# A change to a kernel

A Trainium2 kernel in Tile for eight cores. Each change is traced through the code before it is run; then its result is given, and at the end why.

## The inputs

From the reference program:

~~~python
D_MODEL = 1024
BATCH = 1
SEQ = 256
DEPTH = 2
GRID_W = 64
CTX_LEN = 256
RET_HEADS = 4
RET_QK_HEAD = 128
RET_V_HEAD = 256
RET_QK_WIDTH = RET_HEADS * RET_QK_HEAD
RET_V_WIDTH = RET_HEADS * RET_V_HEAD
CONV_WIDTH = 1024
CONV_TAPS = 3
D_FF = 2816
CHUNK = 128
N_MOD = 9
ROPE_BASE = 10000.0
NORM_EPS = 1e-6
IN_SECTIONS = (RET_QK_WIDTH, RET_V_WIDTH, RET_QK_WIDTH, RET_V_WIDTH, CONV_WIDTH, CONV_WIDTH, CONV_WIDTH, D_MODEL, D_MODEL)
IN_WIDTH = 2 * RET_QK_WIDTH + 2 * RET_V_WIDTH + 3 * CONV_WIDTH + 2 * D_MODEL
KV_WIDTH = RET_QK_WIDTH + RET_V_WIDTH
kernel_name = "hybrid_retention_shortconv_macaron_dit"
_drawn_inputs = setup_float32
def setup_float32(seed: int = 0) -> dict:
    key = jax.random.key(0)
    ks = jax.random.split(key, 20)
    def nrm(k, shape, scale=1.0):
        return jax.random.normal(k, shape, jnp.float32) * scale
    base_decay = jnp.log1p(-jnp.power(2.0, -5.0 - jnp.arange(RET_HEADS, dtype=jnp.float32)))
    return {
        "x": nrm(ks[0], (BATCH, SEQ, D_MODEL)),
        "c": nrm(ks[1], (BATCH, D_MODEL)),
        "ctx": nrm(ks[2], (BATCH, CTX_LEN, D_MODEL)),
        "c_ctx": nrm(ks[3], (D_MODEL,)),
        "norm_w": 1.0 + nrm(ks[4], (DEPTH, 3, D_MODEL), 0.05),
        "w_mod": nrm(ks[5], (DEPTH, D_MODEL, N_MOD * D_MODEL), 0.3 * D_MODEL ** -0.5),
        "b_mod": nrm(ks[6], (DEPTH, N_MOD * D_MODEL), 0.02),
        "ffn1_w_up": nrm(ks[7], (DEPTH, D_MODEL, 2 * D_FF), D_MODEL ** -0.5),
        "ffn1_w_down": nrm(ks[8], (DEPTH, D_FF, D_MODEL), D_FF ** -0.5),
        "w_in": nrm(ks[9], (DEPTH, D_MODEL, IN_WIDTH), D_MODEL ** -0.5),
        "ret_log_decay": base_decay[None, None, :] * (1.0 + nrm(ks[10], (DEPTH, 2, RET_HEADS), 0.05)),
        "conv_w": nrm(ks[11], (DEPTH, CONV_TAPS, CONV_WIDTH), CONV_TAPS ** -0.5),
        "w_ret_out": nrm(ks[12], (DEPTH, RET_V_WIDTH, D_MODEL), RET_V_WIDTH ** -0.5),
        "w_conv_out": nrm(ks[13], (DEPTH, CONV_WIDTH, D_MODEL), CONV_WIDTH ** -0.5),
        "w_out": nrm(ks[14], (DEPTH, D_MODEL, D_MODEL), D_MODEL ** -0.5),
        "ffn2_w_up": nrm(ks[15], (DEPTH, D_MODEL, 2 * D_FF), D_MODEL ** -0.5),
        "ffn2_w_down": nrm(ks[16], (DEPTH, D_FF, D_MODEL), D_FF ** -0.5),
        "final_norm_w": 1.0 + nrm(ks[17], (D_MODEL,), 0.05),
    }
def setup_float32(seed=0):
    import zlib
    import numpy as np
    out = dict(_drawn_inputs(seed))
    spreads = {}
    factors = {'c_ctx': 3.007, 'norm_w': 2.982}
    for name, (base, spread) in spreads.items():
        noise = np.random.default_rng([zlib.crc32(name.encode()), seed]).standard_normal(out[name].shape)
        drawn = base * np.exp(spread * noise) if base else spread * noise
        out[name] = __import__('jax').numpy.asarray(drawn.astype(out[name].dtype))
    for name, factor in factors.items():
        out[name] = (out[name] * factor).astype(out[name].dtype)
    return out
def setup_inputs():
    return {k: jnp.asarray(v).astype(jnp.bfloat16) for k, v in setup_float32(0).items()}
~~~

## The kernel

This version passes the check below.

~~~python
import math
import numpy as np
import concourse.bass as bass
from concourse import mybir
from concourse.kernels.custom_comms import mesh
BF = mybir.dt.bfloat16
F32 = mybir.dt.float32
I32 = mybir.dt.int32
ACT = mybir.ActivationFunctionType
OP = mybir.AluOpType
G8 = [list(range(8))]
P, KT, T, TS = 128, 8, 256, 32
FF = 352
EPS = 1e-6
KSZ = (128, 128, 96)
K4 = ((0, 2), (2, 4), (4, 6), (6, 8))
K8 = tuple((k, k + 1) for k in range(8))
K5 = ((0, 2), (2, 3), (3, 5), (5, 6), (6, 8))
def input_shard_spec():
    ax = ("core_a", "core_b", "hbm")
    return {"x": (None, ax, None), "ctx": (None, ax, None)}
def rope_tables():
    n_freq = 32
    inv = (10000.0 ** (-np.arange(n_freq, dtype=np.float32) / n_freq)).astype(np.float32)
    tok = np.arange(256)
    cos = np.zeros((128, 256), np.float32)
    sin = np.zeros((128, 256), np.float32)
    for blk, pos in ((0, tok // 64), (64, tok % 64)):
        ang = pos[None, :].astype(np.float32) * inv[:, None]
        cos[blk:blk + 32] = np.cos(ang)
        cos[blk + 32:blk + 64] = np.cos(ang)
        sin[blk:blk + 32] = -np.sin(ang)
        sin[blk + 32:blk + 64] = np.sin(ang)
    return cos, sin
def rel_tables():
    j = np.arange(128)[:, None, None]
    rf = np.zeros((2, 128, 4, 128), np.float32)
    rb = np.zeros((2, 128, 4, 128), np.float32)
    mf = np.zeros((2, 128, 4, 128), np.float32)
    mb = np.zeros((2, 128, 4, 128), np.float32)
    for half in range(2):
        i = half * 128 + np.arange(128)[None, None, :]
        jt = np.arange(2)[None, :, None]
        key = jt * 128 + j
        rf[half, :, 0:2] = i + 256 - key
        rb[half, :, 0:2] = 256 - i + key
        mf[half, :, 0:2] = 1.0
        mb[half, :, 0:2] = 1.0
        rf[half, :, 2:4] = np.maximum(i - key, 0)
        rb[half, :, 2:4] = np.maximum(key - i, 0)
        mf[half, :, 2:4] = (i >= key)
        mb[half, :, 2:4] = (key >= i)
    return np.concatenate([rf, rb], 2).reshape(2, 128, 1024), np.concatenate([mf[:, :, 2:], mb[:, :, 2:]], 2).reshape(2, 128, 512)
def kernel(tc, ins, outs):
    nc = tc.nc
    out = outs[0]
    cos_np, sin_np = rope_tables()
    rel_np, msk_np = rel_tables()
    rot_np = np.stack([np.concatenate([cos_np, sin_np, cos_np[:, a:a + 128], sin_np[:, a:a + 128]], 1) for a in (0, 128)])
    rot_d = nc.inline_tensor(rot_np, name="rot_tab")
    rel_d = nc.inline_tensor(np.concatenate([rel_np, msk_np], 2).astype(np.float16), name="rel_tab")
    import ml_dtypes
    eps_hi = float(np.float32(EPS).astype(ml_dtypes.bfloat16))
    eps_lo = float(np.float32(EPS - eps_hi).astype(ml_dtypes.bfloat16))
    perm = np.zeros((128, 128), np.float32)
    for p in range(128):
        perm[p ^ 32, p] = 1.0
    cst = np.concatenate([np.eye(128, dtype=np.float32), perm], 1).astype(ml_dtypes.bfloat16)
    cst_d = nc.inline_tensor(cst, name="cst_tab")
    import contextlib
    with contextlib.ExitStack() as es:
        wp = es.enter_context(tc.sbuf_pool(name="wp", bufs=1))
        cp = es.enter_context(tc.sbuf_pool(name="cp", bufs=1))
        ap = es.enter_context(tc.sbuf_pool(name="ap", bufs=2))
        pA = es.enter_context(tc.psum_pool(name="pA", bufs=5))
        pB = es.enter_context(tc.psum_pool(name="pB", bufs=2))
        es.enter_context(tc.manual_schedule(engines={mybir.EngineType.PE, mybir.EngineType.DVE, mybir.EngineType.Activation}))
        sp_pid = nc.sync.partition_id()
        dv_pid = nc.vector.partition_id()
        sp_h = nc.sync.snap(sp_pid // 2)
        sp_half = nc.sync.snap(sp_pid % 2)
        def ld(dst, src):
            nc.sync.dma_start(out=dst, in_=src)
        warm = cp.tile([128, 8], F32, name="warm")
        nc.vector.memset(warm[:], 0.0)
        cc = cp.tile([18, 128], BF, name="cc")
        ld(cc[0:8, :], ins["c"][0].rearrange("(k p) -> k p", p=128))
        ld(cc[8:16, :], ins["c_ctx"][:].rearrange("(k p) -> k p", p=128))
        bm = [ins["b_mod"][l].rearrange("(t p) -> t p", p=128) for l in range(2)]
        ld(cc[16:18, :], bm[0][bass.ds(sp_pid * 2, 2), :])
        cst_t = cp.tile([128, 256], BF, name="cst_t")
        nc.scalar.dma_start(out=cst_t[:], in_=cst_d[:, :])
        ident = cst_t[:, 0:128]
        permt = cst_t[:, 128:256]
        xin = {}
        for s, nm in (("x", "x"), ("c", "ctx")):
            xin[s] = ap.tile([32, 1024], BF, name="xin_" + s, tag="b4", bufs=8)
            nc.scalar.dma_start(out=xin[s][:], in_=ins[nm][0])
        nc.scalar.activation(warm[:], warm[:], ACT.Silu)
        rot = cp.tile([128, 768], F32, name="rot")
        cos_k, sin_k, cos_q, sin_q = rot[:, 0:256], rot[:, 256:512], rot[:, 512:640], rot[:, 640:768]
        wmA = wp.tile([128, 8, 256], BF, name="wmA", tag="wd", bufs=2)
        wm0 = ins["w_mod"][0].rearrange("(k p) m -> p k m", p=128)
        wm1 = ins["w_mod"][1].rearrange("(k p) m -> p k m", p=128)
        for k in range(0, 8, 4):
            ld(wmA[:, k:k + 4], wm0[:, k:k + 4, bass.ds(sp_pid * 256, 256)])
        st = cp.tile([78, 128], BF, name="st")
        ld(st[0:48, :], ins["norm_w"].rearrange("l i (k p) -> (l i k) p", p=128))
        ld(st[48:56, :], ins["final_norm_w"].rearrange("(k p) -> k p", p=128))
        ld(st[56:62, :], ins["conv_w"].rearrange("l t c -> (l t) c")[:, bass.ds(sp_pid * 128, 128)])
        ld(st[62:69, :], bm[0][bass.ds(sp_pid * 7 + 16, 7), :])
        ld(st[69:78, :], bm[1][bass.ds(sp_pid * 9, 9), :])
        rmt = ap.tile([128, 1536], mybir.dt.float16, name="rmt", tag="b4", bufs=8)
        lgb = cp.tile([128, 4], BF, name="lgb")
        W = {}
        def load_up(l, f):
            wu = wp.tile([128, 2, 8, FF], BF, name="wu", tag="wu", bufs=2)
            src = ins["ffn%d_w_up" % f][l].rearrange("(k p) m -> p k m", p=128)
            for a, b in (K5 if (l, f) == (0, 1) else K8):
                for ab in range(2):
                    ld(wu[:, ab, a:b], src[:, a:b, bass.ds(sp_pid * FF + ab * 2816, FF)])
            W["u", l, f] = wu
        def load_down(l, f):
            wd = wp.tile([128, 3, 1024], BF, name="wd", tag="wd", bufs=2)
            src = ins["ffn%d_w_down" % f][l]
            z = 512 if (l, f) == (0, 1) else 256
            for k in range(3):
                for a in range(0, 1024, z):
                    ld(wd[0:KSZ[k], k, a:a + z], src[bass.ds(sp_pid * FF + k * 128, KSZ[k]), a:a + z])
            W["d", l, f] = wd
        def load_mix(l):
            KM = K8 if l else K5
            src = ins["w_in"][l].rearrange("(k p) m -> p k m", p=128)
            wk = wp.tile([128, 8, 128], BF, name="wk", tag="wk", bufs=2)
            wv = wp.tile([128, 8, 256], BF, name="wv", tag="wv", bufs=2)
            wq = wp.tile([128, 8, 128], BF, name="wq", tag="wq", bufs=2)
            wg = wp.tile([128, 8, 256], BF, name="wg", tag="wg", bufs=2)
            wc = wp.tile([128, 5, 8, 128], BF, name="wc", tag="wc", bufs=2)
            for a, b in KM:
                ld(wk[:, a:b], src[:, a:b, bass.ds(sp_h * 128, 128)])
            for a, b in KM:
                ld(wq[:, a:b], src[:, a:b, bass.ds(sp_h * 128 + 1536, 128)])
            for a, b in KM:
                ld(wv[:, a:b], src[:, a:b, bass.ds(sp_h * 256 + 512, 256)])
            for c in (1, 2, 0):
                for a, b in KM:
                    ld(wc[:, c, a:b], src[:, a:b, bass.ds(sp_pid * 128 + 3072 + c * 1024, 128)])
            for a, b in KM:
                ld(wg[:, a:b], src[:, a:b, bass.ds(sp_h * 256 + 2048, 256)])
            for c in (3, 4):
                for a, b in KM:
                    ld(wc[:, c, a:b], src[:, a:b, bass.ds(sp_pid * 128 + 3072 + c * 1024, 128)])
            wro = wp.tile([128, 8, 128], BF, name="wro", tag="wro", bufs=2)
            wco = wp.tile([128, 8, 128], BF, name="wco", tag="wco", bufs=2)
            for t, n in ((wro, "w_ret_out"), (wco, "w_conv_out")):
                s2 = ins[n][l].rearrange("(k p) m -> p k m", p=128)
                for a, b in KM:
                    ld(t[:, a:b], s2[:, a:b, bass.ds(sp_pid * 128, 128)])
            wo = wp.tile([128, 1024], BF, name="wo", tag="wo", bufs=2)
            for a in (0, 512):
                ld(wo[:, a:a + 512], ins["w_out"][l][bass.ds(sp_pid * 128, 128), a:a + 512])
            W["m", l] = (wk, wv, wq, wg, wc, wro, wco, wo)
        def load_mod(wsrc, n, base):
            w = wp.tile([128, 8, 1152], BF, name="wmB", tag="wmB", bufs=1)
            h = n * 128 // (2 if n == 7 else 3)
            for k in range(8):
                for a in range(0, n * 128, h):
                    ld(w[:, k, a:a + h], wsrc[:, k, bass.ds(sp_pid * (n * 128) + (base + a), h)])
            return w
        load_up(0, 1)
        lsrc = ins["ret_log_decay"].rearrange("l d h -> (l d) h")[:, bass.ds(sp_h, 1)]
        ld(lgb[:].unsqueeze(2), lsrc.partition_broadcast(128))
        for a in range(3):
            ld(rmt[:, a * 512:(a + 1) * 512], rel_d[bass.ds(sp_half, 1), :, a * 512:(a + 1) * 512].rearrange("a p f -> p (a f)"))
        load_down(0, 1)
        wmB = load_mod(wm0, 7, 2048)
        for a in range(3):
            ld(rot[:, a * 256:(a + 1) * 256], rot_d[bass.ds(sp_half, 1), :, a * 256:(a + 1) * 256].rearrange("a p f -> p (a f)"))
        clk = {"t": 0.0}
        def mm(o, w, m, start, stop, n):
            nc.tensor.matmul(o, w, m, start=start, stop=stop)
            clk["t"] += max(n, 64) / 1950.0
        def acc(o, w, y, n, kk=8):
            for k in range(kk):
                mm(o, w(k), y(k), k == 0, k == kk - 1, n)
        pd = pB.tile([128, 512], F32, name="pd", tag="pm", bufs=1)
        wfill = cp.tile([128, 448], BF, name="wfill")
        nc.vector.memset(wfill[:], 0.0)
        turn = {"x": 0, "c": 0}
        def strm(s):
            turn[s] ^= 1
            return s + str(turn[s])
        ones = cp.tile([128, 128], BF, name="ones")
        nc.vector.memset(ones[:], 1.0 / 1024.0)
        ones2 = cp.tile([128, 128], BF, name="ones2")
        nc.vector.memset(ones2[:], 1.0 / 256.0)
        one2 = cp.tile([2, 128], BF, name="one2")
        nc.vector.memset(one2[:], 1.0)
        epsr = cp.tile([2, 128], BF, name="epsr")
        nc.vector.memset(epsr[0:2, :], eps_lo)
        nc.vector.memset(epsr[0:1, :], eps_hi)
        pt = pB.tile([128, 18], BF, name="pt", tag="pb")
        nc.tensor.transpose(pt[:], cc[:], cst_t[0:18, 0:18])
        cT = cp.tile([128, 8, 2], BF, name="cT")
        nc.scalar.activation(cT[:], pt[:, 0:16].rearrange("p (c k) -> p k c", c=2), ACT.Silu)
        vecA = cp.tile([128, 2], F32, name="vecA")
        nc.vector.tensor_copy(vecA[:], pt[:, 16:18])
        xr = {}
        for s in ("x", "c"):
            px = pB.tile([128, 8, 32], BF, name="px", tag="pb")
            for k in range(8):
                nc.tensor.transpose(px[:, k, :], xin[s][:, k * 128:(k + 1) * 128], cst_t[0:32, 0:32])
            xr[s] = cp.tile([128, 8, 32], F32, name="xr_" + s)
            nc.vector.tensor_copy(xr[s][:], px[:])
        def mods(wt, n, bias, name):
            ps = pd[:, 448:448 + n * 2].rearrange("p (t c) -> p t c", c=2)
            for t in range(n):
                for k in range(8):
                    mm(ps[:, t, :], wt[:, k, t * 128:(t + 1) * 128], cT[:, k, :], k == 0, k == 7, 2)
                if t % 3 == 2 and n > 2:
                    yield U(0.0)
            sd = cp.tile([128, n * 2], F32, name="sd_" + name)
            nc.vector.tensor_tensor(sd[:].rearrange("p (t c) -> p t c", c=2), ps, bias.unsqueeze(2).to_broadcast([128, n, 2]), OP.add)
            rv = cp.tile([128, 8, n * 2], F32, name="rv_" + name)
            mesh.tile_mesh_allgather_device(tc, rv[:], sd[:], "R p f -> S p R f", replica_groups=G8, stream="m")
            MV[name] = rv[:].rearrange("p r (t c) -> p (r t) c", c=2)
        MV = {}
        AB = {}
        def derive(l, i, s, mv, base):
            ci = 0 if s == "x" else 1
            sh = mv[:, base:base + 8, ci]
            sc = mv[:, base + 8:base + 16, ci]
            A = cp.tile([128, 8], F32, name="A_%d%d%s" % (l, i, s))
            w = vec[:, (l * 3 + i) * 8:(l * 3 + i) * 8 + 8]
            nc.vector.scalar_tensor_tensor(A[:], sc, 1.0, w, OP.add, OP.mult)
            AB[l, i, s] = (A, sh)
        GT = {}
        def derive_gate(l, i, s, mv, base):
            ci = 0 if s == "x" else 1
            g = cp.tile([128, 8], F32, name="G_%d%d%s" % (l, i, s))
            nc.vector.tensor_scalar(g[:], mv[:, base:base + 8, ci], 0.5, None, OP.mult)
            GT[l, i, s] = g
        def bc_f(a):
            return a.unsqueeze(2).to_broadcast([128, 8, 32])
        def rsqrt(dst, x, n):
            y = ap.tile([128, 128], F32, name="rqy", tag="rqy", bufs=2)
            nc.vector.tensor_scalar(y[:, 0:n].bitcast(I32), x.bitcast(I32), -0.5, float(0x5F375A86), OP.mult, OP.add)
            t = ap.tile([128, 128], F32, name="rqt", tag="rqt", bufs=2)
            for it in range(2):
                nc.vector.scalar_tensor_tensor(t[:, 0:n], x, -0.5, y[:, 0:n], OP.mult, OP.mult)
                nc.vector.tensor_tensor(t[:, 0:n], t[:, 0:n], y[:, 0:n], OP.mult)
                nc.vector.scalar_tensor_tensor(dst if it == 1 else y[:, 0:n], t[:, 0:n], 1.5, y[:, 0:n], OP.add, OP.mult)
        def norm_send(s, A, B, send):
            sq = ap.tile([128, 8, 32], BF, name="sq", tag="sq")
            nc.scalar.activation(sq[:], xr[s][:], ACT.Square)
            xa = ap.tile([128, 8, 32], F32, name="xa", tag="xa_" + s, bufs=1)
            nc.vector.tensor_tensor(xa[:], xr[s][:], bc_f(A), OP.mult)
            yield V(L_SQ)
            ps = pB.tile([128, 32], F32, name="psn", tag="pb")
            for k in range(8):
                mm(ps[:], ones[:], sq[:, k, :], k == 0, False, 32)
            mm(ps[:], one2[:], epsr[:, 0:32], False, True, 32)
            rs = ap.tile([128, 32], F32, name="rs", tag="rs")
            rsqrt(rs[:], ps[:], 32)
            rb = rs[:].unsqueeze(1).to_broadcast([128, 8, 32])
            if B is None:
                nc.vector.tensor_tensor(send, xa[:], rb, OP.mult)
            else:
                nc.vector.tensor_tensor(xa[:], xa[:], rb, OP.mult)
                nc.vector.tensor_tensor(send, xa[:], bc_f(B), OP.add)
        class U(float):
            level = 1
        class V(U):
            level = 0
        L_SQ, L_NORM, L_A2A, L_ACT = 1.4, 5.8, 4.2, 1.1
        Y = {}
        def startup_norm(pt2):
            ps = pB.tile([128, 64], F32, name="psn", tag="pb")
            for j, s in enumerate(("x", "c")):
                sq = ap.tile([128, 8, 32], BF, name="sq", tag="sq")
                nc.scalar.activation(sq[:], xr[s][:], ACT.Square)
                for k in range(8):
                    mm(ps[:, j * 32:(j + 1) * 32], ones[:], sq[:, k, :], k == 0, False, 32)
                mm(ps[:, j * 32:(j + 1) * 32], one2[:], epsr[:, 0:32], False, True, 32)
            nc.tensor.transpose(pt2[:], st[:], cst_t[0:78, 0:78])
            rs = ap.tile([128, 64], F32, name="rs2", tag="rs2", bufs=1)
            rsqrt(rs[:], ps[:], 64)
            return rs
        def startup_send(s, rs):
            derive(0, 0, s, MV["a"], 0)
            A, B = AB[0, 0, s]
            xa = ap.tile([128, 8, 32], F32, name="xa", tag="xa_" + s, bufs=1)
            nc.vector.tensor_tensor(xa[:], xr[s][:], rs.unsqueeze(1).to_broadcast([128, 8, 32]), OP.mult)
            sd = ap.tile([128, 256], BF, name="ysend", tag="ysend")
            nc.vector.tensor_tensor(xa[:], xa[:], bc_f(A[:]), OP.mult)
            nc.vector.tensor_tensor(sd[:].rearrange("p (k t) -> p k t", k=8), xa[:], bc_f(B), OP.add)
            yb = ap.tile([128, 8, 256], BF, name="yb", tag="b4", bufs=8)
            mesh.tile_mesh_allgather_device(tc, yb[:], sd[:], "R p f -> S p R f", replica_groups=G8, stream=strm(s))
            Y[s] = yb[:].rearrange("p r (k t) -> p r k t", k=8)
        def masks():
            lg = cp.tile([128, 4], F32, name="lg")
            nc.vector.tensor_copy(lg[:], lgb[:])
            lns = cp.tile([128, 1], F32, name="lns")
            nc.vector.memset(lns[:], -0.5 * math.log(128.0))
            for l in range(2):
                e = [ap.tile([128, 512], F32, name="dexp%d" % d, tag="mg", bufs=2) for d in range(2)]
                for d in range(2):
                    nc.scalar.activation(e[d][:], rmt[:, d * 512:(d + 1) * 512], ACT.Exp, scale=lg[:, 2 * l + d:2 * l + d + 1], bias=lns[:])
                    nc.vector.tensor_tensor(e[d][:, 256:512], e[d][:, 256:512], rmt[:, 1024 + d * 256:1280 + d * 256], OP.mult)
                dm = cp.tile([128, 512], F32, name="DM%d" % l)
                nc.vector.tensor_tensor(dm[:], e[0][:], e[1][:], OP.add)
                DM.append(dm)
            nc.scalar.activation(warm[:], warm[:], ACT.Silu)
        def norm_gather(s, l, i):
            A, B = AB[l, i, s]
            sd = ap.tile([128, 256], BF, name="ysend", tag="ysend")
            yield from norm_send(s, A[:], B, sd[:].rearrange("p (k t) -> p k t", k=8))
            yb = ap.tile([128, 8, 256], BF, name="yb", tag="b4", bufs=8)
            mesh.tile_mesh_allgather_device(tc, yb[:], sd[:], "R p f -> S p R f", replica_groups=G8, stream=strm(s))
            Y[s] = yb[:].rearrange("p r (k t) -> p r k t", k=8)
            yield L_NORM
        def reduce_update(s, ds, late_gate):
            ar = ap.tile([128, 8, 256], BF, name="ar", tag="b4", bufs=8)
            mesh.tile_mesh_alltoall_device(tc, ar[:], ds[:], replica_groups=G8, stream=strm(s))
            yield V(L_A2A)
            if late_gate is not None:
                yield ("ev", "mod0")
            ps = pB.tile([128, 256], F32, name="pssum", tag="pb")
            acc(ps[:], lambda r: ident, lambda r: ar[:, r, :], 256)
            psv = ps[:].rearrange("p (k t) -> p k t", k=8)
            if late_gate is not None:
                tmp = ap.tile([128, 8, 32], F32, name="tmpu", tag="e1", bufs=8)
                nc.vector.tensor_tensor(tmp[:], psv, bc_f(late_gate()), OP.mult)
                nc.vector.tensor_tensor(xr[s][:], xr[s][:], tmp[:], OP.add)
            else:
                nc.vector.tensor_tensor(xr[s][:], xr[s][:], psv, OP.add)
        def evac_rows(ds, q, ps, gate):
            dst = ds[:].rearrange("p s (m t) -> p s m t", t=32)
            src = ps[:].rearrange("p (m s t) -> p s m t", m=2, s=8)
            if gate is None:
                (nc.scalar.copy if q < 3 else nc.vector.tensor_copy)(dst[:, :, 2 * q:2 * q + 2, :], src)
                return
            for j in range(2):
                m = 2 * q + j
                if q == 3 and j == 0:
                    nc.vector.tensor_scalar(dst[:, :, m, :], src[:, :, j, :], gate[:, m:m + 1], None, OP.mult)
                else:
                    nc.scalar.activation(dst[:, :, m, :], src[:, :, j, :], ACT.Copy, scale=gate[:, m:m + 1])
        def full(ps):
            return ps.rearrange("p (r t) -> p r t", r=8)
        def ffn(s, l, f):
            i = 0 if f == 1 else 2
            y = Y[s]
            wu, wd = W["u", l, f], W["d", l, f]
            hh = ap.tile([128, 3, 256], BF, name="hh", tag="hh")
            for m in range(3):
                z = KSZ[m]
                ps = pA.tile([128, 512], F32, name="psup", tag="pa")
                for ab in range(2):
                    acc(full(ps[0:z, ab * 256:(ab + 1) * 256]), lambda k: wu[:, ab, k, m * 128:m * 128 + z], lambda k: y[:, :, k, :], 256)
                sa = ap.tile([128, 256], F32, name="sa", tag="e1", bufs=8)
                nc.scalar.activation(sa[0:z], ps[0:z, 0:256], ACT.Silu)
                nc.vector.tensor_tensor(hh[0:z, m], sa[0:z], ps[0:z, 256:512], OP.mult)
                yield U(L_ACT) if m == 2 else 0.0
            late = l == 0 and f == 1
            gate = None if late else GT[l, i, s]
            ds = ap.tile([128, 8, 256], BF, name="ds", tag="b4", bufs=8)
            for q in range(4):
                ps = pA.tile([128, 512], F32, name="psdn", tag="pa")
                for j in range(2):
                    mt = 2 * q + j
                    acc(ps[:, j * 256:(j + 1) * 256], lambda k: wd[0:KSZ[k], k, mt * 128:(mt + 1) * 128], lambda k: hh[0:KSZ[k], k], 256, kk=3)
                evac_rows(ds, q, ps, gate)
                if q < 3:
                    yield U(0.0)
            yield from reduce_update(s, ds, (lambda: GT[l, i, s][:]) if late else None)
        KV = {}
        def rope(dst, tb, cos, sin, n):
            pr = pB.tile([128, 256], F32, name="prope", tag="pb")
            mm(pr[:, 0:n], permt, tb, True, True, n)
            t1 = ap.tile([128, 256], F32, name="rt1", tag="e1", bufs=8)
            nc.vector.tensor_tensor(t1[:, 0:n], tb, cos, OP.mult)
            t2 = ap.tile([128, 256], F32, name="rt2", tag="e1", bufs=8)
            nc.vector.tensor_tensor(t2[:, 0:n], pr[:, 0:n], sin, OP.mult)
            nc.vector.tensor_tensor(dst, t1[:, 0:n], t2[:, 0:n], OP.add)
        def proj_k(s, l):
            wk = W["m", l][0]
            y = Y[s]
            ps = pA.tile([128, 512], F32, name="psk", tag="pa")
            acc(full(ps[:, 0:256]), lambda k: wk[:, k], lambda k: y[:, :, k, :], 256)
            kT = ap.tile([128, 256], BF, name="kT", tag="kT_" + s, bufs=1)
            if s == "x":
                kb = ap.tile([128, 256], BF, name="kb", tag="e1", bufs=8)
                nc.scalar.copy(kb[:], ps[:, 0:256])
                return kT, kb
            nc.scalar.copy(kT[:], ps[:, 0:256])
            return kT, None
        def proj_v(s, l):
            wv = W["m", l][1]
            y = Y[s]
            ps = pA.tile([128, 512], F32, name="psv", tag="pa")
            for dt in range(2):
                acc(full(ps[:, dt * 256:(dt + 1) * 256]), lambda k: wv[:, k, dt * 128:(dt + 1) * 128], lambda k: y[:, :, k, :], 256)
            vT = ap.tile([128, 2, 256], BF, name="vT", tag="e1", bufs=8)
            nc.scalar.copy(vT[:].rearrange("p a b -> p (a b)"), ps[:])
            return vT
        def flip_v(s, vT):
            vv = ap.tile([128, 2, 256], BF, name="vv", tag="vv_" + s, bufs=1)
            pv = pB.tile([128, 512], BF, name="pv", tag="pb")
            for tt in range(2):
                for dt in range(2):
                    nc.tensor.transpose(pv[:, tt * 256 + dt * 128:tt * 256 + (dt + 1) * 128], vT[:, dt, tt * 128:(tt + 1) * 128], ident)
                    clk["t"] += 0.07
            nc.scalar.copy(vv[:].rearrange("p a b -> p (a b)"), pv[:])
            return vv
        def ctx_kv(l):
            kT, _ = proj_k("c", l)
            vT = proj_v("c", l)
            yield L_ACT
            KV["c", l] = (kT, flip_v("c", vT))
            EV["kv", l] = clk["t"] + 1.0
        def mixer(s, l):
            y = Y[s]
            wk, wv, wq, wg, wc, wro, wco, wo = W["m", l]
            yh = ap.tile([128, 4, 8, 32], BF, name="yh", tag="yh", bufs=1)
            yf = y.rearrange("p r k t -> p r (k t)")
            nc.vector.tensor_copy(yh[:].rearrange("p r k t -> p r (k t)"), yf[:, bass.ds((dv_pid % 2) * 4, 4), :])
            kT, kb = proj_k(s, l)
            yield 0.0
            vT = proj_v(s, l)
            yield 0.0
            ps = pA.tile([128, 512], F32, name="psq", tag="pa")
            acc(ps[:, 0:128].rearrange("p (r t) -> p r t", r=4), lambda k: wq[:, k], lambda k: yh[:, :, k, :], 128)
            qT = ap.tile([128, 128], BF, name="qT", tag="qT")
            if s == "x":
                rope(kT[:], kb[:], cos_k, sin_k, 256)
                qb = ap.tile([128, 128], BF, name="qb", tag="qb")
                nc.scalar.copy(qb[:], ps[:, 0:128])
            else:
                nc.scalar.copy(qT[:], ps[:, 0:128])
            yield 0.0
            vv = flip_v(s, vT)
            KV[s, l] = (kT, vv)
            if s == "c":
                EV["kv", l] = clk["t"] + 1.0
            psc = pA.tile([128, 512], F32, name="psc", tag="pa")
            for j, c in enumerate((1, 2)):
                acc(full(psc[:, j * 256:(j + 1) * 256]), lambda k: wc[:, c, k], lambda k: y[:, :, k, :], 256)
            if s == "x":
                rope(qT[:], qb[:], cos_q, sin_q, 128)
            cs = ap.tile([128, 256], F32, name="cs", tag="e1", bufs=8)
            nc.scalar.copy(cs[:], psc[:, 0:256])
            u = ap.tile([128, 258], F32, name="u", tag="e1", bufs=8)
            nc.vector.memset(u[:, 0:1], 0.0)
            nc.vector.memset(u[:, 257:258], 0.0)
            nc.vector.tensor_tensor(u[:, 1:257], cs[:], psc[:, 256:512], OP.mult)
            cw = [vec[:, 56 + l * 3 + t:57 + l * 3 + t] for t in range(3)]
            cy = ap.tile([128, 256], F32, name="cy", tag="e1", bufs=8)
            nc.vector.tensor_scalar(cy[:], u[:, 0:256], cw[0], None, OP.mult)
            nc.vector.scalar_tensor_tensor(cy[:], u[:, 1:257], cw[1], cy[:], OP.mult, OP.add)
            nc.vector.scalar_tensor_tensor(cy[:], u[:, 2:258], cw[2], cy[:], OP.mult, OP.add)
            yield 0.0
            psb = pA.tile([128, 512], F32, name="psb", tag="pa")
            acc(full(psb[:, 0:256]), lambda k: wc[:, 0, k], lambda k: y[:, :, k, :], 256)
            csd = ap.tile([128, 256], BF, name="csd", tag="csd")
            nc.vector.tensor_tensor(csd[:], cy[:], psb[:, 0:256], OP.mult)
            cv = ap.tile([128, 8, 256], BF, name="cv", tag="b4", bufs=8)
            mesh.tile_mesh_allgather_device(tc, cv[:], csd[:], "R p f -> S p R f", replica_groups=G8, stream=strm(s))
            yield 0.0
            psg = pA.tile([128, 512], F32, name="psg", tag="pa")
            for dt in range(2):
                acc(psg[:, dt * 128:(dt + 1) * 128].rearrange("p (r t) -> p r t", r=4), lambda k: wg[:, k, dt * 128:(dt + 1) * 128], lambda k: yh[:, :, k, :], 128)
            sg = ap.tile([128, 256], F32, name="sg", tag="e1", bufs=8)
            nc.scalar.activation(sg[:], psg[:, 0:256], ACT.Silu)
            yield 0.0
            if s == "x":
                yield ("ev", ("kv", l))
            keys = ([("c", 0, 0), ("c", 1, 1)] if s == "x" else []) + [(s, 0, 2), (s, 1, 3)]
            j0 = keys[0][2]
            pss = pA.tile([128, 512], F32, name="pss", tag="pa")
            for (ks, jt, slot) in keys:
                mm(pss[:, slot * 128:(slot + 1) * 128], KV[ks, l][0][:, jt * 128:(jt + 1) * 128], qT[:], True, True, 128)
            pT = ap.tile([128, 512], BF, name="pT", tag="pT")
            nc.vector.tensor_tensor(pT[:, j0 * 128:], pss[:, j0 * 128:], DM[l][:, j0 * 128:], OP.mult)
            yield 0.0
            pgt = pA.tile([128, 512], F32, name="pgt", tag="pa")
            acc(full(pgt[:, 0:256]), lambda k: wc[:, 3, k], lambda k: y[:, :, k, :], 256)
            yield 0.0
            pso = pA.tile([128, 512], F32, name="pso", tag="pa")
            for dt in range(2):
                for n, (ks, jt, slot) in enumerate(keys):
                    mm(pso[:, dt * 128:(dt + 1) * 128], KV[ks, l][1][:, jt, dt * 128:(dt + 1) * 128], pT[:, slot * 128:(slot + 1) * 128], n == 0, n == len(keys) - 1, 128)
            osq = ap.tile([128, 256], BF, name="osq", tag="osq")
            nc.scalar.activation(osq[:], pso[:, 0:256], ACT.Square)
            og = ap.tile([128, 256], F32, name="og", tag="e1", bufs=8)
            nc.vector.tensor_tensor(og[:], pso[:, 0:256], sg[:], OP.mult)
            yield V(0.9)
            psn = pB.tile([128, 128], F32, name="psn2", tag="pb")
            for dt in range(2):
                mm(psn[:], ones2[:], osq[:, dt * 128:(dt + 1) * 128], dt == 0, False, 128)
            mm(psn[:], one2[:], epsr[:], False, True, 128)
            ro = ap.tile([128, 128], F32, name="ro", tag="ro")
            rsqrt(ro[:], psn[:], 128)
            osd = ap.tile([128, 256], BF, name="osd", tag="osd")
            nc.vector.tensor_tensor(osd[:].rearrange("p (d t) -> p d t", d=2), og[:].rearrange("p (d t) -> p d t", d=2), ro[:].unsqueeze(1).to_broadcast([128, 2, 128]), OP.mult)
            oa = ap.tile([128, 8, 256], BF, name="oa", tag="b4", bufs=8)
            mesh.tile_mesh_allgather_device(tc, oa[:], osd[:], "R p f -> S p R f", replica_groups=G8, stream=strm(s))
            acc(full(pgt[:, 256:512]), lambda k: wc[:, 4, k], lambda k: y[:, :, k, :], 256)
            gt = ap.tile([128, 512], BF, name="gt", tag="gt_" + s, bufs=1)
            nc.scalar.activation(gt[:], pgt[:], ACT.Tanh, scale=0.5)
            t_o = clk["t"] + 5.0
            yield 0.0
            py = pA.tile([128, 512], F32, name="py", tag="pa")
            acc(py[:, 256:512], lambda k: wco[:, k], lambda k: cv[:, k, :], 256)
            yield V(max(0.0, t_o - clk["t"]))
            oav = oa[:].rearrange("p (h a) (d t) -> p h d a t", a=2, d=2)
            acc(py[:, 0:256].rearrange("p (a t) -> p a t", a=2), lambda k: wro[:, k], lambda k: oav[:, k // 2, k % 2], 256)
            mg = ap.tile([128, 512], F32, name="mg", tag="mg", bufs=2)
            nc.vector.scalar_tensor_tensor(mg[:], gt[:], 1.0, py[:], OP.add, OP.mult)
            mb = ap.tile([128, 256], BF, name="mb", tag="mb")
            nc.vector.tensor_tensor(mb[:], mg[:, 0:256], mg[:, 256:512], OP.add)
            yield V(1.4)
            ds = ap.tile([128, 8, 256], BF, name="ds", tag="b4", bufs=8)
            for q in range(4):
                ps = pA.tile([128, 512], F32, name="pswo", tag="pa")
                for j in range(2):
                    mt = 2 * q + j
                    mm(ps[:, j * 256:(j + 1) * 256], wo[:, mt * 128:(mt + 1) * 128], mb[:], True, True, 256)
                evac_rows(ds, q, ps, GT[l, 1, s])
            yield from reduce_update(s, ds, None)
        EV = {}
        def idle(gap):
            for _ in range(int((gap - 0.5) / 0.5)):
                nc.tensor.matmul(pd[:, 0:448], ident, wfill[:, 0:448], start=True, stop=True)
        def run(gens):
            live = [[r, g, None, getattr(r, "level", 2)] for r, g in gens]
            last = None
            while live:
                best = None
                for n, e in enumerate(live):
                    r = e[0]
                    if e[2] is not None:
                        if e[2] not in EV:
                            continue
                        r = max(r, EV[e[2]])
                    key = (max(r, clk["t"] + 0.15), e[3], e[3] == 2 and e is not last, n)
                    if best is None or key < best[0]:
                        best = (key, e, r)
                assert best is not None, "emission stuck"
                _, e, r = best
                if e[3] == 2:
                    last = e
                if r > clk["t"]:
                    if r - clk["t"] > 1.2:
                        idle(r - clk["t"])
                    clk["t"] = r
                e[2] = None
                try:
                    t00 = clk["t"]; gf = e[1].gi_frame; nm = str(gf.f_locals.get("s")) if gf else ""; v = next(e[1]); print("SEG %6.1f-%6.1f %s wait %s lvl %s" % (t00, clk["t"], nm, v, getattr(v, "level", 2)))
                    e[3] = getattr(v, "level", 2)
                    if isinstance(v, tuple):
                        e[2], e[0] = v[1], clk["t"]
                    else:
                        e[0] = clk["t"] + v
                except StopIteration:
                    live.remove(e)
        DM = []
        for _ in mods(wmA, 2, vecA[:], "a"):
            pass
        pt2 = pB.tile([128, 78], BF, name="pt2", tag="pb")
        rs0 = startup_norm(pt2)
        vec = cp.tile([128, 78], F32, name="vec")
        nc.vector.tensor_copy(vec[:], pt2[:])
        for j, s in enumerate(("x", "c")):
            startup_send(s, rs0[:, j * 32:(j + 1) * 32])
        idle(6.0)
        masks()
        clk["t"] = 12.0
        def mods0():
            yield from mods(wmB, 7, vec[:, 62:69], "b")
            for s in ("x", "c"):
                derive_gate(0, 0, s, MV["b"], 0)
                derive(0, 1, s, MV["b"], 8)
                derive_gate(0, 1, s, MV["b"], 24)
                derive(0, 2, s, MV["b"], 32)
                derive_gate(0, 2, s, MV["b"], 48)
            EV["mod0"] = clk["t"] + 3.0
        def mods1():
            yield from mods(wm1t, 9, vec[:, 69:78], "c")
            for s in ("x", "c"):
                derive(1, 0, s, MV["c"], 0)
                derive(1, 1, s, MV["c"], 24)
                derive_gate(1, 0, s, MV["c"], 16)
            derive_gate(1, 1, "x", MV["c"], 40)
            derive(1, 2, "x", MV["c"], 48)
            derive_gate(1, 2, "x", MV["c"], 64)
            EV["mod1"] = clk["t"] + 3.0
        load_mix(0)
        load_up(0, 2)
        load_down(0, 2)
        wm1t = load_mod(wm1, 9, 0)
        load_up(1, 1)
        load_down(1, 1)
        load_mix(1)
        load_up(1, 2)
        load_down(1, 2)
        def stream(s):
            yield from ffn(s, 0, 1)
            yield from norm_gather(s, 0, 1)
            yield from mixer(s, 0)
            yield from norm_gather(s, 0, 2)
            yield from ffn(s, 0, 2)
            yield ("ev", "mod1")
            yield from norm_gather(s, 1, 0)
            yield from ffn(s, 1, 1)
            yield from norm_gather(s, 1, 1)
            if s == "c":
                yield from ctx_kv(1)
                return
            yield from mixer(s, 1)
            yield from norm_gather(s, 1, 2)
            yield from ffn(s, 1, 2)
        run([(U(24.0), mods0()), (12.0, stream("x")), (12.5, stream("c")), (U(82.0), mods1())])
        yf = ap.tile([128, 8, 32], BF, name="yfin", tag="yfin", bufs=1)
        for _ in norm_send("x", vec[:, 48:56], None, yf[:]):
            pass
        pf = pB.tile([32, 1024], BF, name="pfin", tag="pb")
        for k in range(8):
            nc.tensor.transpose(pf[:, k * 128:(k + 1) * 128], yf[:, k, :], ident)
        fs = ap.tile([32, 1024], BF, name="fs", tag="mg", bufs=2)
        nc.vector.tensor_copy(fs[:], pf[:])
        fa = wp.tile([32, 8, 1024], BF, name="fa", tag="wmB", bufs=1)
        mesh.tile_mesh_allgather_device(tc, fa[:], fs[:], "R p f -> S p R f", replica_groups=G8, stream=strm("x"))
        nc.sync.dma_start(out=out[0].rearrange("(r p) f -> p r f", p=32), in_=fa[:])
~~~

## The check

Each version is built for the chip and then run in the instruction-level simulator with its race detector on. The run must end, and the outputs must be finite and agree with the reference within bounds. A version can fail by a data race, a semaphore race, a deadlock, NaN or inf, wrong values, a read of memory that it has not written, or a refusal by the build. The simulator fills memory that was never written with NaN and refuses most reads of bytes that still belong to an earlier tile. Tile gives a tile its slot at its first write; tiles of one tag take their slots in the order in which the code first writes them, while other ready work may be reordered; a deadlock over slots is found when the kernel is built.

## Change 1, to the kernel above

~~~diff
--- before.py
+++ after.py
@@ -324,7 +324,7 @@
             mesh.tile_mesh_alltoall_device(tc, ar[:], ds[:], replica_groups=G8, stream=strm(s))
             yield V(L_A2A)
             if late_gate is not None:
-                yield ("ev", "mod0")
+                yield ("ev", "mod0", 0)
             ps = pB.tile([128, 256], F32, name="pssum", tag="pb")
             acc(ps[:], lambda r: ident, lambda r: ar[:, r, :], 256)
             psv = ps[:].rearrange("p (k t) -> p k t", k=8)
@@ -460,21 +460,8 @@
             nc.vector.scalar_tensor_tensor(cy[:], u[:, 1:257], cw[1], cy[:], OP.mult, OP.add)
             nc.vector.scalar_tensor_tensor(cy[:], u[:, 2:258], cw[2], cy[:], OP.mult, OP.add)
             yield 0.0
-            psb = pA.tile([128, 512], F32, name="psb", tag="pa")
-            acc(full(psb[:, 0:256]), lambda k: wc[:, 0, k], lambda k: y[:, :, k, :], 256)
-            csd = ap.tile([128, 256], BF, name="csd", tag="csd")
-            nc.vector.tensor_tensor(csd[:], cy[:], psb[:, 0:256], OP.mult)
-            cv = ap.tile([128, 8, 256], BF, name="cv", tag="b4", bufs=8)
-            mesh.tile_mesh_allgather_device(tc, cv[:], csd[:], "R p f -> S p R f", replica_groups=G8, stream=strm(s))
-            yield 0.0
-            psg = pA.tile([128, 512], F32, name="psg", tag="pa")
-            for dt in range(2):
-                acc(psg[:, dt * 128:(dt + 1) * 128].rearrange("p (r t) -> p r t", r=4), lambda k: wg[:, k, dt * 128:(dt + 1) * 128], lambda k: yh[:, :, k, :], 128)
-            sg = ap.tile([128, 256], F32, name="sg", tag="e1", bufs=8)
-            nc.scalar.activation(sg[:], psg[:, 0:256], ACT.Silu)
-            yield 0.0
             if s == "x":
-                yield ("ev", ("kv", l))
+                yield ("ev", ("kv", l), 1)
             keys = ([("c", 0, 0), ("c", 1, 1)] if s == "x" else []) + [(s, 0, 2), (s, 1, 3)]
             j0 = keys[0][2]
             pss = pA.tile([128, 512], F32, name="pss", tag="pa")
@@ -482,10 +469,13 @@
                 mm(pss[:, slot * 128:(slot + 1) * 128], KV[ks, l][0][:, jt * 128:(jt + 1) * 128], qT[:], True, True, 128)
             pT = ap.tile([128, 512], BF, name="pT", tag="pT")
             nc.vector.tensor_tensor(pT[:, j0 * 128:], pss[:, j0 * 128:], DM[l][:, j0 * 128:], OP.mult)
-            yield 0.0
-            pgt = pA.tile([128, 512], F32, name="pgt", tag="pa")
-            acc(full(pgt[:, 0:256]), lambda k: wc[:, 3, k], lambda k: y[:, :, k, :], 256)
-            yield 0.0
+            yield U(0.0)
+            psg = pA.tile([128, 512], F32, name="psg", tag="pa")
+            for dt in range(2):
+                acc(psg[:, dt * 128:(dt + 1) * 128].rearrange("p (r t) -> p r t", r=4), lambda k: wg[:, k, dt * 128:(dt + 1) * 128], lambda k: yh[:, :, k, :], 128)
+            sg = ap.tile([128, 256], F32, name="sg", tag="e1", bufs=8)
+            nc.scalar.activation(sg[:], psg[:, 0:256], ACT.Silu)
+            yield U(0.0)
             pso = pA.tile([128, 512], F32, name="pso", tag="pa")
             for dt in range(2):
                 for n, (ks, jt, slot) in enumerate(keys):
@@ -494,7 +484,13 @@
             nc.scalar.activation(osq[:], pso[:, 0:256], ACT.Square)
             og = ap.tile([128, 256], F32, name="og", tag="e1", bufs=8)
             nc.vector.tensor_tensor(og[:], pso[:, 0:256], sg[:], OP.mult)
-            yield V(0.9)
+            psb = pA.tile([128, 512], F32, name="psb", tag="pa")
+            acc(full(psb[:, 0:256]), lambda k: wc[:, 0, k], lambda k: y[:, :, k, :], 256)
+            csd = ap.tile([128, 256], BF, name="csd", tag="csd")
+            nc.vector.tensor_tensor(csd[:], cy[:], psb[:, 0:256], OP.mult)
+            cv = ap.tile([128, 8, 256], BF, name="cv", tag="b4", bufs=8)
+            mesh.tile_mesh_allgather_device(tc, cv[:], csd[:], "R p f -> S p R f", replica_groups=G8, stream=strm(s))
+            yield V(0.2)
             psn = pB.tile([128, 128], F32, name="psn2", tag="pb")
             for dt in range(2):
                 mm(psn[:], ones2[:], osq[:, dt * 128:(dt + 1) * 128], dt == 0, False, 128)
@@ -505,10 +501,13 @@
             nc.vector.tensor_tensor(osd[:].rearrange("p (d t) -> p d t", d=2), og[:].rearrange("p (d t) -> p d t", d=2), ro[:].unsqueeze(1).to_broadcast([128, 2, 128]), OP.mult)
             oa = ap.tile([128, 8, 256], BF, name="oa", tag="b4", bufs=8)
             mesh.tile_mesh_allgather_device(tc, oa[:], osd[:], "R p f -> S p R f", replica_groups=G8, stream=strm(s))
-            acc(full(pgt[:, 256:512]), lambda k: wc[:, 4, k], lambda k: y[:, :, k, :], 256)
+            t_o = clk["t"] + 5.0
+            yield 0.0
+            pgt = pA.tile([128, 512], F32, name="pgt", tag="pa")
+            for j in range(2):
+                acc(full(pgt[:, j * 256:(j + 1) * 256]), lambda k: wc[:, 3 + j, k], lambda k: y[:, :, k, :], 256)
             gt = ap.tile([128, 512], BF, name="gt", tag="gt_" + s, bufs=1)
             nc.scalar.activation(gt[:], pgt[:], ACT.Tanh, scale=0.5)
-            t_o = clk["t"] + 5.0
             yield 0.0
             py = pA.tile([128, 512], F32, name="py", tag="pa")
             acc(py[:, 256:512], lambda k: wco[:, k], lambda k: cv[:, k, :], 256)
@@ -559,7 +558,7 @@
                     t00 = clk["t"]; gf = e[1].gi_frame; nm = str(gf.f_locals.get("s")) if gf else ""; v = next(e[1]); print("SEG %6.1f-%6.1f %s wait %s lvl %s" % (t00, clk["t"], nm, v, getattr(v, "level", 2)))
                     e[3] = getattr(v, "level", 2)
                     if isinstance(v, tuple):
-                        e[2], e[0] = v[1], clk["t"]
+                        e[2], e[0], e[3] = v[1], clk["t"], v[2]
                     else:
                         e[0] = clk["t"] + v
                 except StopIteration:
@@ -610,7 +609,7 @@
             yield from mixer(s, 0)
             yield from norm_gather(s, 0, 2)
             yield from ffn(s, 0, 2)
-            yield ("ev", "mod1")
+            yield ("ev", "mod1", 0)
             yield from norm_gather(s, 1, 0)
             yield from ffn(s, 1, 1)
             yield from norm_gather(s, 1, 1)
~~~

### Trace

1. The diff, hunk by hunk.
   - `reduce_update`: the event tuple becomes `("ev", "mod0", 0)`. Emission level only.
   - `mixer`, first block: psb/csd/cv (tags pa, csd, b4) and psg/sg (pa, e1) are removed from before the event yield, which becomes `("ev", ("kv", l), 1)`.
   - `mixer`, after pT: the first half of pgt goes out. psg/sg come in between two `U(0.0)` yields, so `wg` and `yh` are read here.
   - After og: psb, csd and the cv gather come in, and the wait becomes `V(0.2)`.
   - After the oa gather: pgt is written whole, with columns 0:256 and 256:512 from `wc` rows 3 and 4.
   - `run`: `e[2], e[0], e[3] = v[1], clk["t"], v[2]`.
   - `stream`: `("ev", "mod1", 0)`.

2. Does every tuple have a third element for `v[2]`? The tuple yields are mod0, `("kv", l)` and mod1, and all three were extended. No IndexError follows.

3. Names and operands. `cy` is written before the event and read by the csd multiply later. `sg` is written before og reads it. `cv` is gathered before py reads it. psg and psb are written by matmuls; each output is 256 fp32 columns (1 KiB) of a one-bank tile. The csd multiply takes `cy` from SBUF and one input from PSUM, which the Trainium skill's PSUM page allows VectorE. `wc[:, 3 + j, k]` gives the same rows 3 and 4 as before.

4. Accumulation in pgt. The two halves are groups of one bank, run one after the other, each with start on its k=0. The second start clears has_written bits but not data, as the skill's PSUM page states, and the first group is already complete. Values hold.

5. Slots of e1, b4 and pa. `cy` now lives across the event, where `sg` lived before, so one long-lived e1 tile replaces another out of 8. cv in b4 is written later and lives for less time; pgt no longer spans pso. These tags are not obviously tighter.

6. The moved psg is another matter, because it is the last reader of `yh`: `yh = ap.tile([128, 4, 8, 32], BF, name="yh", tag="yh", bufs=1)`. There is one slot for both streams. The x stream's psg now follows `yield ("ev", ("kv", l), 1)`. That event is set in the c stream's mixer at layer 0, after `flip_v`, and so after c has written its own `yh` and run psq from it. Can c's `yh` be emitted while x's is still held? That depends on which stream enters the mixer first, so `run` has to be traced.

7. Emission clock, in the printed cost of max(n,64)/1950 (0.1313 for n=256).
   - x ffn m=0,1,2 from 12.0 ends at 18.30, then `U(1.1)` to 19.40.
   - c m=0 runs to 20.40.
   - x at level 1 runs its q=0..3 to 23.55, then V(4.2) to 27.75.
   - c m=1 runs to 25.65.
   - mods0 (24.0, level 1) runs 7 tiles to 27.49, and EV["mod0"] = 30.49.
   - c m=2 runs to 29.59, then waits to 30.69.
   - x reaches its mod0 wait at 29.59, resumes at 30.49, sums to 31.54, and sets V(1.4) to 32.94.
   - c q=0,1 runs to 33.12.
   - x sends its norm at 33.41 and yields 5.8, so r = 39.21 at level 2.
   - c q=2,3 runs to 34.99, with V(4.2) to 39.19.

8. At 39.19 c is picked and yields mod0, now at level 0. Both keys become 39.34, and level 0 wins. c runs its sum to 40.24 and sets V(1.4), ready at 41.64. The next key is x at 40.39, so x enters `mixer("x", 0)` first. Its DVE copy writes the single `yh` slot, and proj_k takes the clock to 41.29.

9. x continues: proj_v to 43.39. Then c's level-0 norm segment runs to 43.68 and yields 5.8 to about 49.48. x does psq and rope to 44.34, then flip_v, psc, q rope and cy to about 46.79. After `yield 0.0`, x resumes straight into the kv event. `if e[2] not in EV: continue` then excludes x, since ("kv", 0) is not in EV. x's psg has not been emitted.

10. The remaining entries are c (49.48) and mods1 (82). c is picked and enters `mixer("c", 0)`. Its first instruction is `nc.vector.tensor_copy(yh[:]...` into a new `yh` tile, which needs the one slot that x's tile holds until x's psg has read it. c then emits proj_k, proj_v and psq. The psq matmuls read c's `yh` through `lambda k: yh[:, :, k, :]`. Only after `flip_v` comes `EV["kv", l] = clk["t"] + 1.0`.

11. The cycle. x's psg matmuls are emitted only after that event, hence after c's psq on the PE. So c's `yh` copy waits for x's psg, x's psg stands behind c's psq, and c's psq waits for c's `yh` copy.

12. Could reordering break the cycle? `tc.manual_schedule` names PE, DVE and Activation; how strictly it fixes their order is not printed. The tag order closes it even without that: c's psq and x's psg both have tag "pa", and tiles of one tag are first written in code order. So x's psg cannot be first written before c's psq. The cycle does not depend on timing.

13. Was this held off before the change? The old psg stood ahead of the event, and the 0.0 yields kept x at level 2 with `e is not last` False, so x stayed ahead of any level-2 c segment. x's `yh` was fully read before c's mixer began. Moving the read past the event removed that.

14. Layer 1 does not repeat it, since c runs `ctx_kv(1)` without `yh`.

15. Weighing. Steps 2 to 5 show no value or addressing fault. The cycle over the one `yh` slot arises at layer 0 with x first in the mixer, which step 8 fixes by a margin: c still has its norm and 5.8 to wait. It should be met when the build assigns slots, before any value is computed. The forecast is a deadlock.

Verdict before the run: it deadlocks (chance of passing: 4 in 100).

### Result

The version deadlocked.

~~~text
concourse.bass_interp.DeadlockException: Deadlock detected!
Tile yh_1110 (needed by I-1111, InstTensorCopy from kernel.py::427) is waiting for a slot of tag 'yh' (without tag= or offset=, a tile's tag is its name) of pool 'ap' (bufs=1); all of that tag's slots are held by yh_984.
Tile wu_595 (needed by I-596, InstDMACopy from kernel.py::83) is waiting for a slot of tag 'wu' (without tag= or offset=, a tile's tag is its name) of pool 'wp' (bufs=2); all of that tag's slots are held by wu_412, wu_467.
If the tiles on a line above must be live at the same time, raise bufs= for their tag or give some of them another tag.
Core 0, ins I-597, InstDMACopy from kernel.py::83 deadlocked waiting for instruction I-596, InstDMACopy from kernel.py::83 to start in instruction I-597
Core 0, ins I-598, InstDMACopy from kernel.py::83 deadlocked waiting for instruction I-597, InstDMACopy from kernel.py::83 to start in instruction I-598
~~~

## Trying a fix

Step 11 of the trace found this cycle. `yh_1110` is the c stream's copy (line 427), and `yh_984` is the x stream's tile in the only slot. `wu_595`, from `load_up(1, 2)`, merely waits behind it. Both streams' `yh` must be live together.

~~~diff
--- before.py
+++ after.py
@@ -423,5 +423,5 @@
             y = Y[s]
             wk, wv, wq, wg, wc, wro, wco, wo = W["m", l]
-            yh = ap.tile([128, 4, 8, 32], BF, name="yh", tag="yh", bufs=1)
+            yh = ap.tile([128, 4, 8, 32], BF, name="yh", tag="yh", bufs=2)
             yf = y.rearrange("p r k t -> p r (k t)")
             nc.vector.tensor_copy(yh[:].rearrange("p r k t -> p r (k t)"), yf[:, bass.ds((dv_pid % 2) * 4, 4), :])
~~~

With two slots, c's copy no longer waits for x's psg, so psq, `flip_v` and the kv event can follow. The cost is 2 KiB per partition; the printed pools total about 192 KiB of roughly 208, before anything the collectives take. The other tiles that x holds at the event have their own tag or a second slot, and e1 holds at most `cy`, `sg` and `og` per stream. A hidden fault in the collectives is the main risk. Chance of passing: 90 in 100.

The patched version passed the check.

The pass confirms that a second `yh` slot removes the deadlock and that no further fault shows in the check; the patched version was not run on a chip. The patch cures the fault, adds no order and keeps the whole change, for 2 KiB per partition. The forecast's "e1 holds at most `cy`, `sg` and `og` per stream" is false: `kb`, `vT`, `cs`, `u` and the rope's tiles also use e1. No other printed place needs mending.

## Why change 1 failed

The deciding rule comes from the code and the stated check: with `bufs=1`, a later tile gets the slot only after the earlier tile's last reader, and tiles of one tag are first written in code order. Before the change, psg was emitted ahead of x's event, so x had finished with `yh` before c's mixer asked for the slot.

On a chip. The build stops while the instructions are being ordered, so no program exists and nothing reaches a chip.

The trace in hindsight. The forecast was right, and steps 6 to 11 decided it. Recounted, the clock gives the trace's numbers: mods0 ends at 27.49, x's norm is ready at 39.21, x enters the mixer at 40.24, and c is next ready at 49.48.

Step 13 also holds. Before the change c's mod0 wait had level 2, so x, the last level-2 entry, would win the tie at 39.34 and enter the mixer at 39.21. Its psb and psg would end at about 47.57, with c's sum and norm still to come and c's mixer at about 56.1.

Step 12 left the strictness of `tc.manual_schedule` open and closed the cycle with tag `pa` instead. The runs confirm the `yh` cycle and do not settle that strictness. The trace named no second fault, and the patched version showed none. The trace did not foresee the `wu` wait, which went away with the cycle.

To carry over. When a change moves the last reader of a `bufs=1` tile below an event that another stream sets, check whether that stream must first write a tile of the same tag before it can set the event.
